# A change to a kernel

A Trainium2 kernel in raw Bass. Each change is traced through the code before it is run; then its result is given, and at the end why.

## The inputs

From the reference program:

~~~python
D_MODEL = 1024
BATCH = 1
SEQ = 512
DEPTH = 2
CHUNK = 64
N_MIXERS = 2
N_MLSTM = (DEPTH + 1) // 2
N_DIFF = DEPTH // 2
M_HEADS = 4
M_DK = D_MODEL // M_HEADS
M_DV = D_MODEL // M_HEADS
M_CONV = 4
M_IN_COLS = 2 * M_HEADS * M_DK + 2 * M_HEADS * M_DV + 2 * M_HEADS
D_HEADS = 8
D_HD = D_MODEL // (2 * D_HEADS)
D_VD = 2 * D_HD
D_IN_COLS = 3 * D_HEADS * D_VD
Q_BLOCK = 128
REL_BUCKETS = 32
REL_MAX_DIST = 128
D_FF = 2816
FFN_CONV = 3
LN_EPS = 1e-5
DEEPNORM_ALPHA = (2.0 * DEPTH) ** 0.25
DEEPNORM_BETA = (8.0 * DEPTH) ** -0.25
CTX_LEN = 256
GRID_W = 64
HEAD_DIM = 64
N_HEADS = D_MODEL // HEAD_DIM
CONV_CH = D_MODEL // 2
FOURIER_CH = D_MODEL // 2
FOURIER_GROUP = 64
CONV_WIDTH = 3
WIN_ROWS = 8
WIN_COLS = 16
D_FF_2 = 4 * D_MODEL
N_MOD = 6
EPS = 1e-6
_drawn_inputs = setup_inputs
def setup_inputs(seed=0):
    out = dict(first_inputs(seed))
    for name, value in second_inputs(seed + 1).items():
        if name != "x":
            out[name + "_2"] = value
    return out
def setup_inputs(seed=0):
    import zlib
    import numpy as np
    out = dict(_drawn_inputs(seed))
    spreads = {}
    factors = {'m_conv_b': 8.0,
     'm_norm_g': 8.0,
     'd_norm_g': 8.0,
     'f_conv_b': 5.436,
     'ctx_2': 24.464,
     'norm_mix_g_2': 5.683,
     'norm_mlp_g_2': 37.688,
     'na_q_g_2': 200.0,
     'na_k_g_2': 200.0,
     'na_rpb_2': 200.0,
     'c_ctx_2': 8.0,
     'na_w_qkv_2': 8.0,
     'na_w_out_2': 8.0}
    for name, (base, spread) in spreads.items():
        noise = np.random.default_rng([zlib.crc32(name.encode()), seed]).standard_normal(out[name].shape)
        drawn = base * np.exp(spread * noise) if base else spread * noise
        out[name] = __import__('jax').numpy.asarray(drawn.astype(out[name].dtype))
    for name, factor in factors.items():
        out[name] = (out[name] * factor).astype(out[name].dtype)
    return out
~~~

## The kernel

This version passes the check below. Parts that the changes do not touch are left out, as marked.

~~~python
from contextlib import ExitStack
import numpy as np
import concourse.bass as bass
from concourse import mybir
F32 = mybir.dt.float32
F32R = mybir.dt.float32r
ALU = mybir.AluOpType
ACT = mybir.ActivationFunctionType
AX = mybir.AxisListType.X
ds = bass.ds
P = 128
D = 1024
KT = D // P
# ... lines 14 to 19 left out
ALPHA = 4.0 ** 0.25
LAMBDA_INIT = 0.8 - 0.6 * float(np.exp(-0.3))
MH, DK = 4, 256
DH, DHD = 8, 64
NH, NHD = 16, 64
GRID = 64
ROWS = T // GRID
WIN = 16
MASKED = -1e30
NA_KEY0 = (0, 64, 192, 256)
NA_STRIP0 = (128, 64, 64, 0)
NA_MASK = (0, 1, 1, 2)
NA_VTILES = (0, 64, 128, 192, 256, 320, 384)
def plan():
    phases, j0, kinds, adas = [], 0, {}, [16]
    def add(kind, n, layer, src, fill, nk=KT, ctx=False, ada=None, **more):
        nonlocal j0
        phases.append(dict(kind=kind, n=n, layer=layer, src=src, fill=fill, nk=nk, ctx=ctx, ada=ada,
                           j0=j0, seen=kinds.get(kind, 0), **more))
        j0 += n
        kinds[kind] = kinds.get(kind, 0) + n
# ... lines 41 to 50 stand in the diff
            up_ada, down_ada = ada[2 * g:2 * g + 2]
            add("up", 2 * tiles, layer, "u", u_fill, ada=up_ada, group=g)
# ... lines 53 to 72 stand in the diff
    add("res2", 8, 3, "o", 24, gate=2)
    mlp(3, 56, h, False)
    assert adas[-1] == NADA
    return phases, j0
NADA = 4 * 48
PHASES, NJ = plan()
def columns():
    at, n = {}, 0
    for name, width in (("bada", 2 * NADA), ("ln_g", 4 * KT), ("ln_b", 4 * KT),
                        ("mconv_w", 16 * 4), ("mconv_b", 16), ("mnorm_g", KT), ("dnorm_g", KT),
                        ("fconv_w", 2 * 3 * 2 * FT), ("fconv_b", 2 * 2 * FT), ("rms_g", 4 * KT),
                        ("abconv_w", 3 * 4), ("qg", 1), ("kg", 1), ("gate_b", 1), ("eps5", 1), ("eps6", 1)):
        at[name] = (n, n + width)
        n += width
# ... lines 87 to 93 stand in the diff
    def __init__(self, engine, semaphore):
        self.engine, self.semaphore, self.count, self.offset = engine, semaphore, 0, 0
    def link(self, instruction):
        instruction.then_inc(self.semaphore, 1)
        self.count += 1
        self.engine.wait_ge(self.semaphore, self.offset + self.count)
    def enter(self, i, per):
        self.start, self.per, self.offset = self.count, per, i * per
    def leave(self, rounds):
        assert self.count - self.start == self.per, (self.count - self.start, self.per)
        self.count, self.offset = self.start + rounds * self.per, 0
def at_least(engine, semaphore, value):
    if not (isinstance(value, int) and value <= 0):
        engine.wait_ge(semaphore, value)
def is_first(i):
    return isinstance(i, int) and i == 0
def rounds(engine, n, body, peel=False, steps=None, per=0):
    first = 0
    if peel:
        if steps:
            steps.enter(0, per)
# ... lines 115 to 117 left out
        first = 1
    if n > first:
        with engine.Fori(first, n) as i:
            if steps:
                steps.enter(i - first if first else i, per)
            body(i)
            if steps:
                steps.leave(n - first)
def build(nc, a, out):
    with ExitStack() as stack:
        sem_made = {}
        def S(name):
            if name not in sem_made:
                sem_made[name] = stack.enter_context(nc.semaphore(name))
            return sem_made[name]
        KB = 1024
# ... lines 134 to 136 left out
        A_B = A_CT + 8 * KB
        A_Y = A_B + 48 * KB
        A_U = A_Y + 24 * KB
        A_W = A_U + 48 * KB
        A_RAW = A_W + 32 * KB
        A_ADA = A_RAW + 8 * KB
        A_T = A_ADA + 8 * KB
        A_C = A_T + 6 * KB
        def at(name, shape, offset, dtype=F32):
            return nc.alloc_sbuf_tensor_at(name, [P] + shape, dtype, offset=offset)
        XT = at("XT", [KT, T], A_X)
        CT = at("CT", [KT, C], A_CT)
        Hh = at("Hh", [KT, TC], A_B, F32R)
        Hl = at("Hl", [KT, TC], A_B + 24 * KB, F32R)
        TG = at("TG", [2, T], A_Y + 16 * KB)
        TA2 = at("TA2", [2, T], A_Y + 20 * KB)
        Uh = at("Uh", [KT, TC], A_U, F32R)
        Ul = at("Ul", [KT, TC], A_U + 24 * KB, F32R)
        U1h = at("U1h", [KT, T], A_U, F32R)
        U1l = at("U1l", [KT, T], A_U + 16 * KB, F32R)
        ZS = at("ZS", [TC], A_U)
        WH = at("WH", [4, KT, P], A_W, F32R)
        WL = at("WL", [4, KT, P], A_W + 16 * KB, F32R)
        RAW = at("RAW", [2, KT, P], A_RAW)
# ... lines 161 to 166 stand in the diff
        SQ = at("SQ", [KT, T], A_B)
        OH = at("OH", [KT, T], A_B, F32R)
        OL = at("OL", [KT, T], A_B + 16 * KB, F32R)
        o = A_C
        IDENT = at("IDENT", [P], o); o += 512
        MEAN = at("MEAN", [P], o); o += 512
        HALF = at("HALF", [P], o); o += 512
        TRI = at("TRI", [P], o); o += 512
        PRM = at("PRM", [NPRM], o); o += (4 * NPRM + 31) // 32 * 32
        MOD = at("MOD", [NADA, 2], o); o += 8 * NADA
        AD = at("AD", [4, 2], o); o += 32
        G2 = at("G2", [KT, 2], o); o += 64
        B2 = at("B2", [KT, 2], o); o += 64
        GATE = at("GATE", [KT, 2], o); o += 64
        COLS = at("COLS", [32], o); o += 128
        FLOOR = at("FLOOR", [16], o); o += 64
        SS = at("SS", [32], o); o += 128
        RSC = at("RSC", [32], o); o += 128
        SM = at("SM", [64], o); o += 256
        assert o <= nc.sbuf_usable_end, (o, nc.sbuf_usable_end)
        QK = at("QK", [16, T], A_B)
# ... lines 188 to 195 left out
        HN = at("HN", [4, D], A_U)
# ... lines 197 to 199 left out
        VD = at("VD", [4, D], A_B + 32 * KB)
        STRIP = at("STRIP", [2, T], A_Y)
        DLAM = at("DLAM", [4 * DHD], A_Y + 4 * KB)
        DTMP = at("DTMP", [4 * DHD], A_Y + 5 * KB)
        PD = at("PD", [2, T], A_Y + 6 * KB)
        OD = at("OD", [2, 4, P], A_Y + 10 * KB)
        DSQ = at("DSQ", [P], A_Y + 14 * KB)
# ... lines 207 to 210 left out
        APR = at("APR", [PRODW], A_Y + 12 * KB)
        ACV = at("ACV", [PRODW], A_Y + 16 * KB)
        FTT = at("FTT", [4, TC], A_Y)
# ... lines 214 to 220 left out
        VN = at("VN", [9, D], A_B + 8 * KB)
        KN = at("KN", [KT, TC], A_B + 44 * KB)
        ON = at("ON", [4, D], A_U)
# ... lines 224 to 233 left out
        NSQ = at("NSQ", [TC], A_B + 68 * KB)
        NRS = at("NRS", [2, TC], A_ADA)
        BANK = [stack.enter_context(nc.psum_tensor(f"bank{b}", [P, T], F32)) for b in range(2)]
        JUNK = stack.enter_context(nc.psum_tensor("junk", [P, 2 * T], F32))
        BANK += [JUNK[:, 0:T], JUNK[:, T:2 * T]]
        BANK += [stack.enter_context(nc.psum_tensor(f"bank{b}", [P, T], F32)) for b in range(4, 8)]
        def banks_of(p):
            if p["kind"] == "res" and p["layer"] == 1:
                return (0, 1, 2, 3)
            return (0, 1, 4, 7) if p["layer"] < 2 else (0, 1)
        VT_BANKS = ((0, 1, 4, 5), (6, 7, 0, 1))
        D_BACK = (2, 3, 2, 3, 2, 3, 4, 5)
        def bank_of(p, u):
            b = banks_of(p)
            return BANK[b[u % len(b)]]
        def prm(name, i=0, n=1):
            c = COL[name][0]
            return PRM[:, ds(c + i, n)]
        block = stack.enter_context(nc.Block())
        phases, njobs = PHASES, NJ
        E_READY = {"u": "u_ready", "h": "h_ready", "o": "o_ready"}
# ... lines 255 to 261 stand in the diff
        hb = sqb = yb = gates = 0
        for p in PHASES:
            if p["kind"] in ("res", "res2") or (p["kind"] == "down" and p["group"] == 0):
                gates += 1
                p["gates"] = gates
                if p["layer"] < 2:
                    p["ybase"] = yb
                    yb += p["n"]
            if p["kind"] == "up":
                p["hbase"] = hb
                hb += p["n"] // 2
            if p["kind"] == "mlp_up":
                p["hbase"] = hb
                hb += p["n"]
            if p["kind"] == "res2" or (p["kind"] == "down" and p["last"] and p["layer"] == 2):
                p["sqbase"] = sqb
                sqb += p["n"]
        def norm_after(p):
            if p["kind"] == "res" or (p["kind"] == "down" and p["last"] and p["layer"] < 2):
                return "ln", 2 * p["layer"] + (p["kind"] == "down"), False
            if p["kind"] == "res2":
                return "rms", 2 * (p["layer"] - 2) + 1, p["layer"] == 2
            if p["kind"] == "down" and p["last"] and p["layer"] == 2:
                return "rms", 2, True
            return None
        D_J0 = next(p["j0"] for p in PHASES if p["kind"] == "qkd")
        D_RES = D_J0 + 16
        D_N = DH * 4
        F_J_END = next(p["j0"] for p in PHASES if first(p, "res2", 2))
        @block.sync
        def _(sp):
            sp.dma_start(CB[:, 0], a["cb"][0]).then_inc(S("cb_land"), 16)
# ... lines 294 to 297 left out
            def load_ada(j, s):
                at_least(sp, S("ada_done"), j - 1)
                sp.dma_start(ADA[:, s], a["ast"][ds(j, 1)].rearrange("a p n -> (a p) n")).then_inc(S(f"ada_land{s}"), 16)
            for j in range(16):
                at_least(sp, S("ada_done"), j - 7)
# ... lines 303 to 314 left out
            for n, p in enumerate(phases):
                def body(i, p=p, ada_before=None):
                    for u in range(4):
                        if not (p["j0"] == 0 and is_first(i) and u < 2):
                            load_raw(i * 4 + (p["j0"] + u), u % 2)
                        if ada_before is not None:
                            load_ada(ada_before + u, u % 2)
                        elif not is_first(i) and p["ada"] is not None:
                            load_ada(i * 4 + (p["ada"] - 4 + u), u % 2)
# ... lines 324 to 327 left out
                pending = p["ada"] + p["n"] - 4 if p["ada"] is not None else None
# ... lines 329 to 334 left out
        def norm_pool(pool, p):
            idx = 2 * p["layer"] + (p["kind"] == "down")
# ... lines 337 to 346 left out
        def _(pool):
# ... lines 348 to 369 left out
            def biases(p):
                if first(p, "res2", 3):
# ... lines 372 to 385 left out
            for n, p in enumerate(phases):
                def body(i, p=p):
                    for u in range(4):
                        lo(i * 4 + (p["j0"] + u), u, u % 2)
                if p["kind"] == "qkd":
                    diff_pool()
                if p["kind"] == "qkd" or first(p, "res", 1):
                    before = p
                    continue
                for u in range(3):
                    lo(p["j0"] + u, u, u % 2)
# ... lines 397 to 399 left out
                lo(p["j0"] + 3, 3, 1)
# ... lines 401 to 417 left out
        def ffn_conv(p, i, u):
            c0, b0 = COL["fconv_w"][0] + 3 * 2 * FT * p["layer"], COL["fconv_b"][0] + 2 * FT * p["layer"]
            tile = 8 * p["group"] + u // 2 + FT * (u % 2)
# ... lines 421 to 515 left out
        def after_act(act, p, ln_act, rms_act, steps):
# ... lines 517 to 524 left out
            elif not is_last:
                rms_act(what[1], what[2])
        @block.scalar
        def _(act):
            steps = Steps(act, S("act_step"))
            def round_hi(j, u):
                at_least(act, S("pe_job"), j - 3)
                act.wait_ge(S(f"raw_land{u % 2}"), j // 2 * 16 + 16)
                act.activation(WH[:, u], RAW[:, u % 2], ACT.Copy).then_inc(S("hi_done"), 1)
            def diff_act(residual):
                act.wait_ge(S("u_ready"), 24)
                act.preload_act_table_set("natural_log_exp_and_others")
                act.dma_start(DLAM[:], a["dlam"]).then_inc(S("dlam_land"), 16)
                for h in range(2):
                    load_strip(act, h)
                def copy_job(j, dst):
                    act.wait_ge(S("pe_job"), j + 1)
                    act.activation(dst, BANK[j % 2][:], ACT.Copy).then_inc(S("bank_read"), 1)
                round_hi(D_J0 + 3, 3)
                copy_job(D_J0, QD[:, 0])
                round_hi(D_J0 + 4, 0)
                for it in range(D_N + 5):
# ... lines 547 to 552 stand in the diff
                    if 1 <= it <= D_N:
                        diff_exp(act, it - 1)
                    if b == 0 and t <= DH:
                        round_hi(D_J0 + 2 * t + 3, (2 * t + 3) % 4)
                    if b == 2 and t < DH:
                        copy_job(D_J0 + 2 * t, QD[:, t])
                        round_hi(D_J0 + 2 * t + 4, (2 * t + 4) % 4)
                    if 2 <= it < D_N + 2:
                        n_keys = P * ((it - 2) % 4 + 1)
                        act.wait_ge(S("d_turned"), it - 1)
                        if it >= 4:
                            act.wait_ge(S("d_av"), it - 3)
                        act.activation(PTD[:, it % 2, 0:n_keys], BANK[6][:, 0:n_keys], ACT.Copy).then_inc(S("d_pt"), 1)
                    if 3 <= it < D_N + 3:
                        diff_square(act, it - 3)
                        if (it - 3) % 4 == 3:
                            diff_root(act, (it - 3) // 4, steps)
                    if b == 1 and 1 <= t - 1 <= DH - 2:
                        act.wait_ge(S("strip_used"), 4 * (t - 1))
                        load_strip(act, t)
                    if b == 0 and it >= 8:
                        h = (it - 8) // 4
# ... lines 575 to 580 left out
            def round_next(i, p, u):
                c = p["j0"] + u + 3
# ... lines 583 to 590 left out
            act.wait_ge(S("cb_land"), 16)
            act.activation(CB[:, 0], CB[:, 0], ACT.Silu).then_inc(S("cb_ready"), 1)
# ... lines 593 to 626 left out
            def rms_act(k, ctx):
                act.wait_ge(S("ms_sum"), k + 1)
                steps.link(act.activation(RS[:, 0:T], BANK[5][:], ACT.Sqrt, bias=prm("eps6")))
                if ctx:
                    steps.link(act.activation(RS[:, T:TC], BANK[6 if k else 3][:, 0:C], ACT.Sqrt, bias=prm("eps6")))
                act.sem_inc(S("rms_root"), 1)
                for t in range(KT):
                    act.wait_ge(S("rms_normed"), 8 * k + t + 1)
                    for dst in (Uh, UF):
                        ins = act.activation(dst[:, t, 0:T], UF[:, t, 0:T], ACT.Identity, bias=B2[:, t, 0:1], scale=G2[:, t, 0:1])
                        if ctx:
# ... lines 638 to 640 left out
            def epilogue(i, p, u):
                kind = p["kind"]
                j = i * 4 + (p["j0"] + u)
                jj = i * 4 + (p["seen"] + u)
                jl = i * 4 + u
                bank, cbank = bank_of(p, u), BANK[2 + u % 2]
                if kind == "qk":
                    act.wait_ge(S("bank_read"), j + 1)
                    act.activation(flat(QK[:, ds(jl, 1)]), TT[:, u % 2, 0:T], ACT.Silu).then_inc(S("silu_done"), 1)
                elif kind in ("v", "na_v"):
# ... lines 651 to 659 left out
                elif kind == "gate_o":
                    act.wait_ge(S("pe_job"), j + 1)
                    act.activation(flat(OS[:, ds(jl, 1)]), bank[:], ACT.Sigmoid).then_inc(S("bank_read"), 1)
                elif kind == "vt":
# ... lines 664 to 667 left out
                elif kind == "up":
                    half, pair = u // 2, i * 2 + (p["seen"] // 2 + u // 2)
# ... lines 670 to 674 left out
                    if not (is_first(i) and half == 0):
# ... lines 676 to 679 left out
                elif kind == "mlp_up":
                    w = TC if p["ctx"] else T
# ... lines 682 to 684 left out
                    if p["ctx"]:
# ... lines 686 to 689 left out
                elif kind == "res" or (kind == "down" and p["group"] == 0 and p["layer"] < 2):
# ... lines 691 to 694 left out
                elif kind == "res2" or (kind == "down" and p["last"] and p["layer"] == 2):
# ... lines 696 to 698 left out
                    if p["ctx"]:
                        ins = act.activation(TT[:, 1, T:TC], flat(CT[:, ds(jl, 1)]), ACT.Square)
                    ins.then_inc(S("x_sq"), 1)
                elif kind == "ab":
                    act.wait_ge(S("pe_job"), j + 1)
                    if u == 0:
                        at_least(act, S("ab_prod"), i)
                        act.activation(AXT[:, 0:T], bank[:], ACT.Copy)
                        act.activation(AXT[:, T:TC], cbank[:, 0:C], ACT.Copy).then_inc(S("bank_read"), 1)
                    elif u == 2:
                        act.wait_ge(S("bank_read"), j + 1)
                        act.activation(flat(OH2[:, ds(i, 1), 0:T]), ACV[:, 1:1 + T], ACT.Copy)
                        act.activation(flat(OH2[:, ds(i, 1), T:TC]), ACV[:, T + 2:T + 2 + C], ACT.Copy).then_inc(S("ab_hi"), 1)
                    elif u == 3:
                        act.activation(flat(FTT[:, ds(i, 1), 0:T]), bank[:], ACT.Copy)
                        act.activation(flat(FTT[:, ds(i, 1), T:TC]), cbank[:, 0:C], ACT.Copy).then_inc(S("bank_read"), 1)
                elif kind in ("na_q", "na_k"):
                    act.wait_ge(S("pe_job"), j + 1)
                    dst = QN if kind == "na_q" else KN
                    ins = act.activation(dst[:, ds(jl, 1), 0:T].rearrange("p a (w r) -> p (a r) w", r=ROWS),
                                         bank[:].rearrange("p (r w) -> p r w", r=ROWS), ACT.Copy)
                    if kind == "na_k":
                        ins = act.activation(flat(KN[:, ds(jl, 1), T:TC]), cbank[:, 0:C], ACT.Copy)
                    ins.then_inc(S("bank_read"), 1)
                    if kind == "na_k":
                        head_norm_act(act, i, u, 0)
            for n, p in enumerate(phases):
# ... lines 726 to 741 stand in the diff
                if first(p, "res", 0):
                    act.wait_ge(S("pe_job"), p["j0"])
                    act.dma_start(SEL[:], a["sel"]).then_inc(S("sel_land"), 16)
                    act.wait_ge(S("gate_cols"), 1)
                    act.activation(FLOOR[:], COLS[:, 16:32], ACT.Exp, scale=-1.0).then_inc(S("floor"), 1)
                    for h in range(MH):
                        for s in range(4):
                            act.wait_ge(S("m_arg"), 4 * h + s + 1)
                            act.activation(WT[:, s, 0:T - P * s], WT[:, s, 0:T - P * s], ACT.Exp, scale=-1.0)\
                                .then_inc(S("m_weight"), 1)
                        if h >= 1:
                            mlstm_squares(act, h - 1)
                    mlstm_squares(act, MH - 1)
                    act.wait_ge(S("act_ss"), MH * 4)
                    act.activation(RSC[:, 0:16], SS[:, 0:16], ACT.Sqrt, scale=1.0 / DK, bias=prm("eps5")).then_inc(S("m_root"), 1)
                    for t in range(KT):
                        act.wait_ge(S("m_out"), t + 1)
                        act.activation(OH[:, t], OS[:, t], ACT.Copy).then_inc(S("o_hi"), 1)
                if p["kind"] == "qkd":
                    diff_act(phases[n + 1])
                    continue
                if first(p, "res2", 2):
                    act.wait_ge(S("pe_job"), p["j0"])
# ... lines 765 to 776 left out
                if first(p, "res2", 3):
# ... lines 778 to 786 left out
                elif p["kind"] == "vt":
                    body(0)
                    body(1)
                elif first(p, "res", 1):
                    body(1)
                else:
                    rounds(act, n_rounds, body, peel=peeled(p) or p["kind"] == "up")
                if p["kind"] == "up":
                    ffn_gelu(act, p["j0"] + p["n"] - 1, 1)
                    ffn_hi(act, p["n"] // 2 - 1, (p["seen"] + p["n"]) // 2 - 1, 1)
# ... lines 797 to 805 left out
        def mlstm_pe(pe):
# ... lines 807 to 819 left out
            for h in range(MH):
                if h >= 2:
                    pe.wait_ge(S("m_arg"), 4 * (h - 1))
                elif h == 1:
# ... lines 824 to 838 left out
        def values_pe(pe, p):
            for j in range(8):
                half, i = divmod(j, 4)
                pe.wait_ge(S("lo_done"), p["j0"] + j + 1)
                for kk in range(2):
                    k = 2 * i + kk
                    if half == 0:
                        pe.wait_ge(S("u_ready"), p["fill"] + k + 1)
                    for b in range(4):
                        if half == 1 and k == 0 and b >= 2:
                            pe.wait_ge(S("bank_read"), p["j0"] + b - 1)
# ... lines 850 to 854 left out
        def diff_pe(pe):
# ... lines 856 to 883 left out
                    pe.wait_ge(S("strip_used"), it)
                for c in range(2):
                    mm = pe.matmul(BANK[4 + c][:, 0:P * (b + 1)], QD[64 * c:64 * c + 64, h, b * P:(b + 1) * P],
                                   QD[64 * c:64 * c + 64, 8 + h, 0:P * (b + 1)], start=True, stop=True)
                mm.then_inc(S("d_score"), 1)
            def turn(it):
                h, b = divmod(it, 4)
                pe.wait_ge(S("d_p"), it + 1)
                if it >= 1:
                    pe.wait_ge(S("d_pt"), it)
                for s in range(b + 1):
                    mm = pe.transpose(BANK[6][:, s * P:(s + 1) * P], PD[:, it % 2, s * P:(s + 1) * P], IDENT[:])
                mm.then_inc(S("d_turned"), 1)
            def av(it):
                h, b = divmod(it, 4)
                pe.wait_ge(S("d_pt"), it + 1)
                if it >= 1:
                    pe.wait_ge(S("d_sq"), it)
                for s in range(b + 1):
                    mm = pe.matmul(BANK[7][:, 0:P], PTD[:, it % 2, s * P:(s + 1) * P], VD[:, s, h * P:(h + 1) * P],
                                   start=s == 0, stop=s == b)
# ... lines 905 to 913 stand in the diff
                for b in range(4):
                    mm = pe.transpose(BANK[D_BACK[h]][:, b * P:(b + 1) * P], OD[:, h % 2, b], IDENT[:])
                mm.then_inc(S("d_back"), 1)
            for b in range(4):
                projection(0, b)
            for it in range(D_N + 3):
                t, b = it // 4 + 1, it % 4
                if it < D_N - 4:
                    projection(t, b)
                else:
                    residual(it - (D_N - 4), (0, 2, 1))
                if b == 0 and it >= 8:
                    turn_back((it - 8) // 4)
                if it < D_N:
                    scores(it)
                if 2 <= it < D_N + 2:
                    turn(it - 2)
                if it >= 3:
                    av(it - 3)
                if it >= D_N - 4:
                    residual(it - (D_N - 4), (3,))
# ... lines 935 to 1009 left out
        def _(pe):
            pe.wait_ge(S("gate_lo"), 1)
            for k in range(KT):
                pe.wait_ge(S("u_ready"), k + 1)
# ... lines 1014 to 1016 left out
            def v_turn(i, p, u):
                kind = p["kind"]
                j = i * 4 + (p["j0"] + u)
                jj = i * 4 + (p["seen"] + u)
# ... lines 1021 to 1032 left out
            def head_norm_pe(i, p, u):
                isv = p["kind"] == "na_v"
# ... lines 1035 to 1042 left out
            def stream(i, p):
                for u in range(4):
                    j = i * 4 + (p["j0"] + u)
# ... lines 1046 to 1050 left out
                    for k in range(p["nk"]):
                        if k == 5 and p["kind"] in ("na_k", "na_v") and not (u == 0 and is_first(i)):
# ... lines 1053 to 1055 left out
                        for m, (w, x) in enumerate(((WH, xh), (WH, xl), (WL, xh))):
                            mm = pe.matmul(bank_of(p, u)[:], w[:, u, k], x[:, k, 0:T], start=st and m == 0, stop=en and m == 2)
                            if p["ctx"]:
# ... lines 1059 to 1061 left out
                    if p["kind"] in ("v", "na_v") and not (u == 0 and is_first(i)):
# ... lines 1063 to 1074 left out
            def rms_pe(k, ctx):
                pe.wait_ge(S("zsq_sum"), k)
                mm = pe.matmul(BANK[5][:], MEAN[:], ZS[:, 0:T], start=True, stop=True)
                if ctx:
                    mm = pe.matmul(BANK[6][:, 0:C], MEAN[:], ZS[:, T:TC], start=True, stop=True)
                mm.then_inc(S("ms_sum"), 1)
            for n, p in enumerate(phases):
                if first(p, "v", 0):
# ... lines 1083 to 1089 left out
                if first(p, "res", 0):
                    mlstm_pe(pe)
                if p["kind"] == "vt":
# ... lines 1093 to 1097 left out
                if first(p, "res2", 2):
                    fourier_pe(pe)
                if first(p, "res2", 3):
                    neighbourhood_pe(pe)
                if first(p, "res", 1):
                    stream(1, p)
                else:
                    rounds(pe, p["n"] // 4, lambda i, p=p: stream(i, p), peel=peeled(p) or p["kind"] in ("v", "na_v", "na_k"))
                if p["kind"] in ("na_k", "na_v"):
                    head_norm_pe(p["n"] // 4 - 1, p, 3)
                if p["kind"] in ("v", "na_v"):
                    v_turn(p["n"] // 4 - 1, p, 3)
                what = norm_after(p)
                if what and what[0] == "ln":
                    ln_pe(what[1])
                    if what[1] == 3 and p is not phases[-1]:
                        for t in range(KT):
                            pe.wait_ge(S("x_sq0"), t + 1)
                            mm = pe.matmul(BANK[5][:], MEAN[:], UF[:, t, 0:T], start=t == 0, stop=t == KT - 1)
                        mm.then_inc(S("ms_sum"), 1)
                elif what and p is not phases[-1]:
                    rms_pe(what[1], what[2])
        @block.vector
        def _(dve):
            steps = Steps(dve, S("dve_step"))
            link = steps.link
            def mod(layer, vec, w=0, n=1):
                m0 = layer * 48 + vec * 8
                return MOD[:, m0:m0 + 8, w:w + n]
# ... lines 1127 to 1139 stand in the diff
                ada_sum(i, a0, u, ADA[:, u % 2])
            def ada_out(i, a0):
                w = ada_width(a0, i)
                dve.wait_ge(S("ada_done"), i * 4 + (a0 + 4))
                dve.tensor_tensor(MOD[:, ds(i * 4 + a0, 4), 0:w], AD[:, :, 0:w],
# ... lines 1145 to 1158 stand in the diff
                for w in range(n):
                    link(dve.tensor_tensor(G2[:, :, w:w + 1], G2[:, :, w:w + 1],
                                           PRM[:, c0:c0 + 8].rearrange("p (t a) -> p t a", a=1), ALU.mult))
                link(dve.tensor_copy(B2[:, :, 0:n], mod(layer, vec, 0, n)))
            def u_lo():
                for t in range(KT):
                    dve.wait_ge(S("uf_done"), t + 1)
                    dve.tensor_tensor(U1l[:, t], UF[:, t, 0:T], U1h[:, t].bitcast(F32), ALU.subtract).then_inc(S("u_ready"), 1)
            dve.wait_ge(S("prm_land"), 16)
            dve.wait_ge(S("cb_ready"), 1)
            for g in range(4):
                for u in range(4):
                    j = 4 * g + u
                    dve.wait_ge(S(f"ada_begin{j % 8}"), 16 * (j // 8 + 1))
                    ada_sum(g, 0, u, ADA0[:, j % 8])
                ada_out(g, 0)
            dve.wait_ge(S("ada_evac"), 4)
            link(dve.tensor_scalar(G2[:, :, 0:1], mod(0, 1), 1.0, None, ALU.add))
            dve.tensor_copy(B2[:, :, 0:1], mod(0, 0)).then_inc(S("g2_done"), 1)
            u_lo()
            dve.wait_ge(S("gates_pe"), 1)
# ... lines 1180 to 1204 left out
            def residual_begin(i, p, u):
                jl = i * 4 + u
                dve.wait_ge(S("bank_read"), i * 4 + (p["j0"] + u + 1))
                dve.scalar_tensor_tensor(out=flat(XT[:, ds(jl, 1)]), in0=flat(XT[:, ds(jl, 1)]), scalar=ALPHA, in1=TT[:, u % 2, 0:T],
                                         op0=ALU.mult, op1=ALU.add).then_inc(S("y_used"), 1)
                if p["kind"] == "res":
                    dve.wait_ge(S("y_used"), i * 4 + (p["ybase"] + u + 1))
                    sum_x(jl)
            def residual(i, p, u, bank, cbank):
                jl, j = i * 4 + u, i * 4 + (p["j0"] + u)
# ... lines 1215 to 1217 left out
                if p["ctx"]:
# ... lines 1219 to 1222 left out
            def square_sum(i, p, u):
                w = TC if p["ctx"] else T
# ... lines 1225 to 1228 left out
            def epilogue(i, p, u):
                kind = p["kind"]
                j = i * 4 + (p["j0"] + u)
                jj = i * 4 + (p["seen"] + u)
                jl = i * 4 + u
                w = TC if p["ctx"] else T
                bank, cbank = bank_of(p, u), BANK[2 + u % 2]
                if kind == "qk":
# ... lines 1237 to 1240 left out
                elif kind == "v":
# ... lines 1242 to 1246 left out
                elif kind == "na_k":
                    head_norm_dve(i, u, 0)
                elif kind == "na_v":
# ... lines 1250 to 1255 left out
                elif kind == "up":
                    half, pair = u // 2, i * 2 + (p["seen"] // 2 + u // 2)
                    dve.wait_ge(S("tap_done"), jj + 1)
                    conv((TG if u % 2 else TA2)[:, half], bank, 3, *ffn_conv(p, i, u), begun=True)
                    if not (is_first(i) and half == 0):
# ... lines 1261 to 1264 left out
                elif kind == "mlp_up":
# ... lines 1266 to 1268 left out
                    if p["ctx"]:
# ... lines 1270 to 1275 left out
                elif kind == "res" or (kind == "down" and p["group"] == 0 and p["layer"] < 2):
                    residual_begin(i, p, u)
                elif kind == "res2" or kind == "down":
                    residual(i, p, u, bank, cbank)
                    if kind == "res2" or (p["last"] and p["layer"] == 2):
                        square_sum(i, p, u)
                    elif p["last"] and p["layer"] == 3:
                        dve.sem_inc(S("x_final"), 1)
                    elif p["last"]:
                        sum_x(jl)
                elif kind == "ab":
# ... lines 1287 to 1299 left out
                    elif u == 2:
                        dve.wait_ge(S("pe_job"), j + 1)
                        link(dve.tensor_tensor(ACV[:, 1:1 + T], ACV[:, 1:1 + T], bank[:], ALU.mult))
                        dve.tensor_tensor(ACV[:, T + 2:T + 2 + C], ACV[:, T + 2:T + 2 + C], cbank[:, 0:C], ALU.mult)\
                            .then_inc(S("bank_read"), 1)
                        dve.wait_ge(S("ab_hi"), i + 1)
                        link(dve.tensor_tensor(flat(OL2[:, ds(i, 1), 0:T]), ACV[:, 1:1 + T],
                                               flat(OH2[:, ds(i, 1), 0:T]).bitcast(F32), ALU.subtract))
                        link(dve.tensor_tensor(flat(OL2[:, ds(i, 1), T:TC]), ACV[:, T + 2:T + 2 + C],
                                               flat(OH2[:, ds(i, 1), T:TC]).bitcast(F32), ALU.subtract))
                        dve.sem_inc(S("ab_lo"), 1)
                        dve.sem_inc(S("o_ready"), 1)
            def head_norm_dve(i, u, s0):
                src, w = (KN, TC) if s0 else (QN, T)
                dve.wait_ge(S("n_root"), i * 4 + (s0 + u + 1))
                link(dve.reciprocal(NRS[:, u % 2, 0:w], NRS[:, u % 2, 0:w]))
                tile = flat(src[:, ds(i * 4 + u, 1), 0:w])
                dve.scalar_tensor_tensor(out=tile, in0=tile, scalar=prm("kg") if s0 else SM[:, 40:41], in1=NRS[:, u % 2, 0:w],
                                         op0=ALU.mult, op1=ALU.mult).then_inc(S("n_scaled"), 1)
            def links(p):
                kind = p["kind"]
# ... lines 1321 to 1327 stand in the diff
                link(dve.tensor_scalar(GATE[:, :, 0:w], mod(p["layer"], p["gate"], 0, w), 1.0 if p["layer"] < 2 else 0.0, None, ALU.add))
                dve.sem_inc(S("gate_ready"), 1)
            def ln(p, idx, nxt):
                layer = p["layer"]
                dve.sem_inc(S("z_sum"), 1)
                if idx != 3:
                    if idx % 2 == 0:
                        ln_gains(layer, 3, idx)
                    else:
                        ln_gains(layer + 1, 0, idx)
                dve.wait_ge(S("mean_sum"), idx + 1)
                for t in range(KT):
                    dve.tensor_tensor(XT[:, t], XT[:, t], BANK[5][:], ALU.subtract).then_inc(S("centred"), 1)
                dve.wait_ge(S("std_done"), idx + 1)
                link(dve.reciprocal(RS[:, 0:T], RS[:, 0:T]))
                for t in range(KT):
                    dve.tensor_tensor(XT[:, t], XT[:, t], RS[:, 0:T], ALU.mult).then_inc(S("normed"), 1)
                    if idx != 3 and t >= 1:
                        lo_one(UFILL[idx], t - 1)
                if idx != 3:
                    lo_one(UFILL[idx], KT - 1)
            def lo_one(fill, t, ctx=False):
                w = TC if ctx else T
                dve.wait_ge(S("uf_done"), 8 * fill + t + 1)
                if fill < 4:
                    dve.tensor_tensor(U1l[:, t], UF[:, t, 0:T], U1h[:, t].bitcast(F32), ALU.subtract).then_inc(S("u_ready"), 1)
                    return
                dve.tensor_tensor(Ul[:, t, 0:w], UF[:, t, 0:w], Uh[:, t, 0:w].bitcast(F32), ALU.subtract).then_inc(S("u_ready"), 1)
            def rms(k, layer, vec, idx, ctx):
                if k > 0:
                    dve.sem_inc(S("zsq_sum"), 1)
                rms_gains(layer, vec, idx)
                w = TC if ctx else T
                dve.wait_ge(S("rms_root"), k + 1)
                link(dve.reciprocal(RS[:, 0:w], RS[:, 0:w]))
                for t in range(KT):
# ... lines 1364 to 1366 left out
                    if ctx:
                        ins = dve.tensor_tensor(UF[:, t, T:TC], CT[:, t], RS[:, T:TC], ALU.mult)
                    ins.then_inc(S("rms_normed"), 1)
                    if t >= 1:
                        lo_one(4 + k, t - 1, ctx)
                lo_one(4 + k, KT - 1, ctx)
# ... lines 1373 to 1535 left out
            for n, p in enumerate(phases):
                if first(p, "res", 0):
# ... lines 1538 to 1540 left out
                    continue
                if first(p, "v", 0):
                    dve.wait_ge(S("gate_cols_pe"), 1)
                    dve.tensor_copy(COLS[:], BANK[2][:, 0:32]).then_inc(S("gate_cols"), 1)
                if p["kind"] == "na_k":
                    link(dve.tensor_scalar(SM[:, 40:41], prm("qg"), NHD ** -0.5, None, ALU.mult))
                if first(p, "ab", 2):
                    link(dve.memset(APR[:], 0.0))
                if first(p, "res2", 2):
                    fourier_dve()
                if first(p, "res2", 3):
                    neighbourhood_dve()
                if p["j0"] and p["kind"] in ("qk", "up", "mlp_up", "down", "res", "res2"):
                    dve.wait_ge(S("bank_read"), p["j0"])
                if "gates" in p:
                    before_res(p)
                if p["kind"] in ("res", "res2") or (p["kind"] == "down" and p["last"]):
                    link(dve.memset(ZS[:], 0.0))
                def body(i, p=p):
                    for u in range(4):
                        if p["ada"] is not None:
                            ada_job(i, p["ada"], u)
# ... lines 1563 to 1570 stand in the diff
                    ffn_prod(dve, pair, 1)
                    ffn_lo(dve, p["n"] // 2 - 1, pair, 1)
                what = norm_after(p)
                is_last = p is phases[-1]
                if what and what[0] == "ln":
                    ln(p, what[1], None)
                    if what[1] == 3:
                        if not is_last:
                            rms(0, 2, 0, 0, True)
                elif what and not is_last:
                    k = what[1]
                    if k == 1:
                        rms(1, 2, 3, 2, True)
                    elif k == 2:
                        rms(2, 3, 0, 1, True)
                    else:
                        rms(3, 3, 3, 3, False)
def feature_columns(v):
    return v.reshape(-1, P).T
def jobs(w, row_tiles, col_tiles):
    k, n = w.shape
    blocks = w.reshape(k // P, P, n // P, P)
# ... lines 1593 to 1604 left out
def layout(i):
# ... lines 1606 to 1612 left out
    def ffn(l):
        for g in range(3):
            tiles = list(range(8 * g, min(8 * g + 8, FT)))
            st.append(jobs(i["f_w_up"][l], every, [c for t in tiles for c in (t, FT + t)]))
            st.append(jobs(i["f_w_down"][l], tiles, range(KT)))
    def mlp(l):
        for g in range(MLP_GROUPS):
            st.append(jobs(i["mlp_w1_2"][l], every, range(8 * g, 8 * g + 8)))
            st.append(jobs(i["mlp_w2_2"][l], list(range(8 * g, 8 * g + 8)), range(KT)))
    ffn(0)
    d_in = i["d_w_in"][0]
    st += [wide_jobs(d_in[:, 2 * D:]), jobs(d_in, every, [c for h in range(DH) for c in (h, DH + h)]),
           jobs(i["d_w_out"][0], every, range(KT))]
    ffn(1)
    st += [jobs(i["ab_w_in_2"][0], every, [c for t in range(4) for c in (t, 4 + t, 8 + t, 12 + t)]),
           jobs(i["ab_w_out_2"][0], every, range(KT))]
    mlp(0)
    st += [jobs(i["na_w_qkv_2"][0], every, range(24)), jobs(i["na_w_out_2"][0], every, range(KT))]
    mlp(1)
    a["wst"] = np.concatenate(st)
    assert a["wst"].shape[0] == NJ
    a["ast"] = np.concatenate([w.T.reshape(48, P, D) for w in (*i["w_ada"], *i["ada_w_2"])])
    a["cb"] = np.stack([np.broadcast_to(v.reshape(1, D), (P, D)) for v in (i["c"], i["c_2"], i["c_ctx_2"])])
# ... lines 1636 to 1662 left out
    a["mean"] = np.full((P, P), 1.0 / D, f)
# ... lines 1664 to 1692 left out
def kernel(**inputs):
# ... lines 1694 to 1703 left out
    return np.ascontiguousarray(xt.transpose(1, 0, 2).reshape(D, T).T)[None]
~~~

## The check

Each version is built for the chip and then run in the instruction-level simulator with its race detector on. The run must end, and the outputs must be finite and agree with the reference within bounds. A version can fail by a data race, a semaphore race, a deadlock, NaN or inf, wrong values, a read of memory that it has not written, or a refusal by the build. The simulator fills memory that was never written with NaN and refuses most reads of bytes that still belong to an earlier tile.

## Change 1, to the kernel above

~~~diff
--- before.py
+++ after.py
@@ -41,10 +41,10 @@
         if ada is not None:
             assert ada == adas[-1]
             adas.append(ada + n)
-    add("qk", 16, 0, "u", 0, ada=16)
-    add("v", 8, 0, "u", 0, ada=32)
-    add("gate_o", 8, 0, "u", 0, ada=40)
-    add("res", 8, 0, "o", 0, gate=2, ada=48)
+    add("qk", 16, 0, "u", 0)
+    add("v", 8, 0, "u", 0, ada=16)
+    add("gate_o", 8, 0, "u", 0, ada=24)
+    add("res", 8, 0, "o", 0, gate=2, ada=32)
     def ffn(layer, u_fill, h_fill, ada):
         for g in range(3):
             tiles = min(KT, FT - g * KT)
@@ -53,20 +53,21 @@
             add("down", KT, layer, "h", h_fill, nk=tiles, ada=down_ada, group=g, last=g == 2, gate=5)
             h_fill += tiles
         return h_fill
-    h = ffn(0, 8, 0, (56, 72, 80, 96, 104, 116))
-    add("vt", 8, 1, "u", 16, ada=124)
+    h = ffn(0, 8, 0, (40, 56, 64, 80, None, None))
+    add("vt", 8, 1, "u", 16, ada=88)
     add("qkd", 16, 1, "u", 16)
     add("res", 8, 1, "o", 8, gate=2)
-    h = ffn(1, 24, h, (132, 148, 156, 172, 180, None))
+    h = ffn(1, 24, h, (96, 112, 120, 136, None, None))
     add("ab", 16, 2, "u", 32, ctx=True)
     add("res2", 8, 2, "o", 16, ctx=True, gate=2)
-    def mlp(layer, u_fill, h_fill, ctx):
+    def mlp(layer, u_fill, h_fill, ctx, ada=None):
         for g in range(MLP_GROUPS):
-            add("mlp_up", KT, layer, "u", u_fill, ctx=ctx, group=g)
-            add("down", KT, layer, "h", h_fill, ctx=ctx, group=g, last=g == 3, gate=5)
+            up_ada, down_ada = (ada + 16 * (g - 1), ada + 16 * (g - 1) + 8) if ada and g else (None, None)
+            add("mlp_up", KT, layer, "u", u_fill, ctx=ctx, ada=up_ada, group=g)
+            add("down", KT, layer, "h", h_fill, ctx=ctx, ada=down_ada, group=g, last=g == 3, gate=5)
             h_fill += KT
         return h_fill
-    h = mlp(2, 40, h, True)
+    h = mlp(2, 40, h, True, ada=144)
     add("na_q", 8, 3, "u", 48)
     add("na_k", 8, 3, "u", 48, ctx=True)
     add("na_v", 8, 3, "u", 48, ctx=True)
@@ -87,7 +88,7 @@
     return at, n
 COL, NPRM = columns()
 def ada_width(a, i=1):
-    return 2 if 96 <= a < 156 or (a == 156 and is_first(i)) else 1
+    return 2 if 96 <= a < 152 or (a == 152 and is_first(i)) else 1
 def flat(ap):
     return ap.rearrange("p a n -> p (a n)")
 class Steps:
@@ -161,6 +162,8 @@
         ADA = at("ADA", [2, D], A_ADA)
         ADA0 = at("ADA0", [8, D], A_B + 16 * KB)
         CB = at("CB", [2, D], A_CT)
+        CB2 = at("CB2", [2, D], A_Y)
+        AJ = at("AJ", [D], A_Y + 8 * KB)
         TT = at("TT", [2, TC], A_T)
         RS = at("RS", [TC], A_T)
         UF = at("UF", [KT, TC], A_Y)
@@ -255,7 +258,7 @@
         def gate_of(tile, w=0):
             return GATE[:, ds(tile, 1), w:w + 1].rearrange("p a b -> p (a b)")
         def peeled(p):
-            return p["j0"] == 0 or (p["seen"] == 0 and p["kind"] in ("v", "up", "na_k", "na_v", "res"))
+            return p["j0"] == 0 or p["ada"] == 152 or (p["seen"] == 0 and p["kind"] in ("v", "up", "na_k", "na_v", "res"))
         def first(p, kind, layer):
             return p["kind"] == kind and p["layer"] == layer and not (p.get("group") or 0)
         NA_J_END = next((p["j0"] for p in PHASES if first(p, "res2", 3)))
@@ -547,6 +550,10 @@
                     t, b = it // 4 + 1, it % 4
                     if b == 0 and t <= DH:
                         copy_job(D_J0 + 2 * t - 1, QD[:, 8 + t - 1])
+                    if it == 5:
+                        act.wait_ge(S("ada_done"), 96)
+                        for w in range(2):
+                            act.dma_start(CB[:, w], a["cb"][1 + w]).then_inc(S("cb_land"), 16)
                     if it == 1:
                         act.wait_ge(S("lam_sums"), 1)
                         act.activation(SM[:, 2:4], SM[:, 0:2], ACT.Exp).then_inc(S("lam_exp"), 1)
@@ -726,16 +733,21 @@
                 if p["kind"] in ("v", "vt", "gate_o", "down", "ab", "na_q", "na_k", "na_v"):
                     act.wait_ge(S("bank_read"), p["j0"])
                 if p["ada"] == 96:
-                    act.wait_ge(S("ada_done"), 96)
-                    for w in range(2):
-                        act.dma_start(CB[:, w], a["cb"][1 + w]).then_inc(S("cb_land"), 16)
                     act.wait_ge(S("cb_land"), 48)
                     for w in range(2):
                         act.activation(CB[:, w], CB[:, w], ACT.Silu).then_inc(S("cb_ready"), 1)
+                if first(p, "down", 2):
+                    act.wait_ge(S("u_ready"), 48)
+                    for w in range(2):
+                        act.dma_start(CB2[:, w], a["cb"][1 + w]).then_inc(S("cb_land"), 16)
+                if p["ada"] == 144:
+                    act.wait_ge(S("cb_land"), 80)
+                    for w in range(2):
+                        act.activation(CB2[:, w], CB2[:, w], ACT.Silu).then_inc(S("cb_ready"), 1)
                 if first(p, "ab", 2):
                     act.dma_start(DCS[:], a["dcs"]).then_inc(S("dcs_land"), 16)
                 if p["kind"] == "down" and p["layer"] == 1 and p["last"]:
-                    act.wait_ge(S("ada_done"), NADA)
+                    act.wait_ge(S("ada_done"), 144)
                     act.dma_start(CT[:], a["ct"]).then_inc(S("ct_land"), 16)
                 if first(p, "v", 0):
                     act.wait_ge(S("silu_done"), 16)
@@ -905,9 +917,7 @@
                 mm.then_inc(S("d_av"), 1)
             def turn_back(h):
                 pe.wait_ge(S("d_scaled"), 4 * h + 4)
-                if h == 0:
-                    pe.wait_ge(S("ada_done"), 132)
-                elif h >= 6:
+                if h >= 6:
                     pe.wait_ge(S("strip_used"), D_N)
                 elif h >= 2:
                     pe.wait_ge(S("d_out"), h - 1)
@@ -1127,13 +1137,14 @@
             def ada_sum(i, a0, u, tile):
                 if u == 0:
                     at_least(dve, S("ada_evac"), i + a0 // 4)
+                cb, unread = (CB2, AJ) if a0 >= 144 else (CB, JUNK)
                 if ada_width(a0, i) == 2:
                     dve.wait_ge(S("ada_done"), i * 4 + (a0 + u))
-                    dve.tensor_tensor_reduce(JUNK[:], tile, CB[:, 0], 1.0, 0.0, ALU.mult, ALU.add, AD[:, u, 0:1])
-                    dve.tensor_tensor_reduce(tile, tile, CB[:, 1], 1.0, 0.0, ALU.mult, ALU.add, AD[:, u, 1:2])\
+                    dve.tensor_tensor_reduce(unread[:], tile, cb[:, 0], 1.0, 0.0, ALU.mult, ALU.add, AD[:, u, 0:1])
+                    dve.tensor_tensor_reduce(tile, tile, cb[:, 1], 1.0, 0.0, ALU.mult, ALU.add, AD[:, u, 1:2])\
                         .then_inc(S("ada_done"), 1)
                 else:
-                    dve.tensor_tensor_reduce(tile, tile, CB[:, 0], 1.0, 0.0, ALU.mult, ALU.add, AD[:, u, 0:1])\
+                    dve.tensor_tensor_reduce(tile, tile, cb[:, 0], 1.0, 0.0, ALU.mult, ALU.add, AD[:, u, 0:1])\
                         .then_inc(S("ada_done"), 1)
             def ada_job(i, a0, u):
                 dve.wait_ge(S(f"ada_land{u % 2}"), i * 32 + (16 * ((a0 - 16 + u) // 2) + 16))
@@ -1145,14 +1156,14 @@
                                   PRM[:, ds(i * 8 + (COL["bada"][0] + 2 * a0), 8)].rearrange("p (a b) -> p a b", b=2)[:, :, 0:w],
                                   ALU.add).then_inc(S("ada_evac"), 1)
             def ln_gains(layer, vec, idx):
-                dve.wait_ge(S("ada_evac"), 12 * (layer + 1))
+                dve.wait_ge(S("ada_evac"), 12 * layer + 2 * vec + 4)
                 g, b = (PRM[:, COL[n][0] + 8 * idx:COL[n][0] + 8 * idx + 8].rearrange("p (t a) -> p t a", a=1) for n in ("ln_g", "ln_b"))
                 link(dve.tensor_scalar(G2[:, :, 1:2], mod(layer, vec + 1), 1.0, None, ALU.add))
                 link(dve.tensor_tensor(B2[:, :, 0:1], G2[:, :, 1:2], b, ALU.mult))
                 link(dve.tensor_tensor(B2[:, :, 0:1], B2[:, :, 0:1], mod(layer, vec), ALU.add))
                 link(dve.tensor_tensor(G2[:, :, 0:1], G2[:, :, 1:2], g, ALU.mult))
             def rms_gains(layer, vec, idx):
-                dve.wait_ge(S("ada_evac"), 12 * (layer + 1))
+                dve.wait_ge(S("ada_evac"), 12 * layer + 2 * vec + 4)
                 c0 = COL["rms_g"][0] + 8 * idx
                 n = 1 if (layer, vec) == (3, 3) else 2
                 link(dve.tensor_scalar(G2[:, :, 0:n], mod(layer, vec + 1, 0, n), 1.0, None, ALU.add))
@@ -1321,7 +1332,7 @@
                 ends = kind in ("res", "res2") or (kind == "down" and p["last"] and p["layer"] < 3)
                 return {"qk": 3 * 4, "up": 4, "ab": 4 + 3, "na_k": 4, "na_v": 4}.get(kind, 4 if ends else 0)
             def before_res(p):
-                dve.wait_ge(S("ada_evac"), 12 * (p["layer"] + 1))
+                dve.wait_ge(S("ada_evac"), 12 * p["layer"] + 2 * p["gate"] + 2)
                 if p["layer"] < 2 and (p["kind"] == "down" or p["layer"] == 1):
                     dve.wait_ge(S("x_done"), 8 * (2 * p["layer"] + (p["kind"] == "down")))
                 w = 2 if p["layer"] == 2 else 1
@@ -1563,8 +1574,8 @@
                         epilogue(i, p, u)
                     if p["ada"] is not None:
                         ada_out(i, p["ada"])
-                if p["ada"] == 96:
-                    dve.wait_ge(S("cb_ready"), 3)
+                if p["ada"] in (96, 144):
+                    dve.wait_ge(S("cb_ready"), 3 if p["ada"] == 96 else 5)
                 rounds(dve, p["n"] // 4, body, peel=peeled(p) or p["kind"] == "up", steps=steps, per=links(p))
                 if p["kind"] == "up":
                     pair = (p["seen"] + p["n"]) // 2 - 1
~~~

### Trace

1. The hunks, in order.
 - `plan()`: `qk` loses its ada jobs. `v`, `gate_o` and `res` get 16, 24 and 32. The first `ffn` gets 40, 56, 64, 80 and then none. `vt` gets 88. The second `ffn` gets 96, 112, 120, 136. `mlp(2)` gets 144 to 191 over groups 1 to 3.
 - `ada_width`: the bound 156 becomes 152.
 - New SBUF names: `CB2` (8 KiB at `A_Y`) and `AJ` (4 KiB at `A_Y + 8 KB`).
 - `peeled`: adds `p["ada"] == 152`.
 - `diff_act`: at `it == 5`, loads `CB` after `ada_done` 96. The load at ada 96 goes, and the Silu stays.
 - ACT phase loop: loads `CB2` at the first layer-2 `down`, Silu at ada 144. The `CT` load waits for 144 instead of `NADA`.
 - `turn_back`: drops the wait for `ada_done` 132.
 - `ada_sum`: selects `CB2`/`AJ` from 144 on.
 - `ln_gains`, `rms_gains`, `before_res`: finer `ada_evac` thresholds.
 - DVE waits for `cb_ready` 3 or 5.

2. Do the ada numbers chain? v 16–23, gate_o 24–31, res 32–39. The first ffn's group sizes are 16, 8, 16, 8: 40–55, 56–63, 64–79, 80–87. vt 88–95. The second ffn 96–111, 112–119, 120–135, 136–143. For `mlp(2)`, g=1 gives 144 and 152, g=2 gives 160 and 168, g=3 gives 176 and 184, ending at 192 = `NADA`. `assert ada == adas[-1]` and `assert adas[-1] == NADA` both hold.

3. Are the finer `ada_evac` thresholds met? One `ada_out` covers 4 jobs, and a vector of 8 tiles is 2 evacuations.
 - `before_res` layer 0, gate 2, needs 6, which is 24 jobs; `v` ends at 24.
 - `ln_gains(0, 3)` needs 10, which is 40 jobs; `res` ends at 40.
 - Layer-0 `down` needs 12, which is 48 jobs; `up` group 0 ends at 56.
 - `ln_gains(1, 0)` needs 16 against 22 done. Layer-1 `res` needs 18 (24 done by then), `ln_gains(1, 3)` 22 and layer-1 `down` 24.
 - `rms_gains(2, 0)` needs 28 and layer-2 `down` needs 36, which is 144 jobs, the end of the second ffn.
 - `rms_gains(3, 0)` needs 40, which is 160 jobs, and 192 are done.
 DVE issues all of these increments ahead of its own waits, so none hangs.

4. Is `CB` overwritten while DVE still needs the old vector? At `it == 5` ACT executes `act.wait_ge(S("ada_done"), 96)`. Jobs up to 95 belong to `vt`, and `ada_done` rises only when a reduction completes. The last four `ADA` loads of `vt` go out in the sync engine's following phase body, where `load_raw` waits only for low parts whose high parts ACT made earlier. `cb_land` reaches 16 + 32 = 48 before the Silu, matching `wait_ge(..., 48)`, a full count over all the DMAs. `cb_ready` is then 1 + 2 = 3. This closes.

5. Does `CT` overwrite `CB` (both at `A_CT`) too early? From `a0 >= 144` the reductions read `CB2`, so the last reader of `CB` is job 143. `act.wait_ge(S("ada_done"), 144)` covers it.

6. Do `CB2` and `AJ` collide with `UF` at `A_Y`? ACT waits for `u_ready` 48 first. Fills 0 to 5 give 6 × 8 = 48, so fill 5's `lo_one` has finished reading all of `UF`. `cb_land` goes 48 + 32 = 80, `cb_ready` becomes 5, and DVE waits for 5 at ada 144. The next printed write of `UF` is DVE's own, in `rms(2, ...)`, after all of its `CB2` reads and `AJ` writes. `AJ` is rewritten only after a wait on `ada_done`. Whether an unprinted buffer at `A_Y` is live in the layer-2 MLP is left out.

7. Does removing the wait for 132 in `turn_back` expose banks 2 and 3? `JUNK` is written only for two-column widths, which now start at ada 96, in layer 1's ffn. `D_BACK` use is earlier, and DVE enters `up` after `bank_read` reaches `p["j0"]`. From 144 the discarded product goes to `AJ` in SBUF, so the layer-2 context banks 2 and 3 are not written by it. This closes.

8. Which jobs are computed with two columns, and which are read with two? The new rule is `2 if 96 <= a < 152 or (a == 152 and is_first(i)) else 1`, where `a` is the phase's base `a0`, not the job.
 - Phases 96 to 144: two columns, jobs 96–151.
 - Phase 152 is a `down` with n = 8, so two rounds. `peeled` makes it `body(0)`, then `Fori(1, 2)`. Round 0, jobs 152–155: `is_first(0)` is true, width 2.
 - Round 1, jobs 156–159: `is_first(i)` is false, width 1.
 `ada_out` uses the same width: `MOD[:, ds(i * 4 + a0, 4), 0:w]` with w = 1 writes `MOD[:, 156:160, 0:1]`. Column 1 of those four rows is not written.

9. Is that column read? After the last layer-2 `down`, DVE calls `rms(2, 3, 0, 1, True)`, hence `rms_gains(3, 0, 1)`. There `n = 1 if (layer, vec) == (3, 3) else 2` gives n = 2. `mod(3, 1, 0, 2)` has m0 = 3·48 + 8 = 152, so it is `MOD[:, 152:160, 0:2]`. The `tensor_scalar` into `G2[:, :, 0:2]` therefore reads `MOD[:, 156:160, 1]`. Did the passing code write it? There phase 148 covered 148–155, and phase 156's first round covered 156–159 at width 2. The old rule stopped at exactly 160; the new one stops at 156.

10. Could another write fill it? `MOD` has its own space in the `A_C` run, and no printed alias or memset covers it. The other `ada_out` calls write other rows. The wait for `ada_evac` 40 only counts rounds and is satisfied although column 1 was skipped. So the bytes still hold the simulator's NaN fill: NaN + 1.0 goes into `G2[:, 4:8, 1]`, and the multiplication by `rms_g` keeps it. The layer-3 context is normalised with that gain before feeding `na_k` and `na_v` (`ctx=True`), so it spreads through attention to the result.

11. Weighing: the schedule, the thresholds and the `CB`/`CB2` hand-over close on printed lines. The width rule fails on every schedule: four rows of the layer-3 context scale are never produced, yet are read in `rms_gains`. Since the unwritten bytes are supplied as NaN, the forecast is NaN arising at `G2` on the way to the output. A report naming the unwritten read itself is the nearest alternative.

Verdict before the run: it produces NaN or inf (chance of passing: 4 in 100).

### Result

The version read memory that it had not written, or went out of bounds.

~~~text
RuntimeError: Attempt to read data for sbuf tensor MOD_79 (id: 36) accessed memory that's partially uninitialized
~~~

## Trying a fix

Steps 8 to 10 found this: `MOD_79` is partially uninitialized because column 1 of rows 156 to 159 is never written, yet `rms_gains(3, 0, 1)` reads it. The repair must give both rounds of phase 152 width 2; no other printed `mod` read needs more columns.

~~~diff
--- before.py
+++ after.py
@@ -89,5 +89,5 @@
 COL, NPRM = columns()
 def ada_width(a, i=1):
-    return 2 if 96 <= a < 152 or (a == 152 and is_first(i)) else 1
+    return 2 if 96 <= a < 160 else 1
 def flat(ap):
     return ap.rearrange("p a n -> p (a n)")
~~~

Phase 152 now computes and stores two columns in both rounds, so `MOD[:, 152:160, 0:2]` is complete before `rms_gains` reads it. The extra product goes to `AJ`, behind the existing `ada_done` wait, and increment counts and space stay unchanged. Peeling phase 152 is no longer needed but harmless. The remaining risk is a fault in layer 3 that the stop at `MOD` hid, such as a left-out use of `A_Y`; a pass is much likelier. Chance of passing: 88 in 100.

The patched version passed the check.

The run confirms the cause and, in the simulator only, that the patched version passes, with no later fault behind the stop; it was not run on a chip. The patch cures the fault: it produces the missing values. Round 1 of phase 152 now takes the two-column branch of `ada_sum`, so it also runs that branch's wait on `ada_done`; no other wait is added. It gives up only the narrower width that change 1 set for one round. The peeling of phase 152 stays; by the code nothing now needs it.

## Why change 1 failed

Every column that a later read takes must have been produced for every row it takes. The rule comes from the code, the stop from the message. Before the change, phase 148 and the first round of phase 156 together stored two columns for rows 148 to 159. A chip would take leftover SBUF bytes as the context gain, so by the code it is harmed too (not run).

The trace in hindsight. Steps 8 and 9 decided it and found the cause. The kind of failure was forecast wrongly.

Step 10 is false: "NaN + 1.0 goes into `G2[:, 4:8, 1]`"; the run stopped on the read of `MOD`. Step 11 is false likewise: "the forecast is NaN arising at `G2`"; the true report is the unwritten read, which the step kept only as nearest alternative.

The recounted thresholds of step 3 (6, 10, 12, 16, 18, 22, 24, 28, 36, 40) agree. The runs showed no second fault. Step 6 left unprinted buffers at `A_Y` open, and part of step 4 rests on sync lines left out; the patched version, which keeps both hand-overs, reports no fault there, in the simulator only.

To carry over. When a renumbering moves job ranges between phases, recompute per round every width rule keyed on the phase base, and compare the rows and columns written with those the later reader takes; where they fall short, expect the simulator to refuse the read itself.
